# Layer-A attention: scores and value products as three-pass float32r matmuls on high and low parts

A Trainium2 kernel in raw Bass, reviewed for correctness before it was run.

## The reference

~~~python
import math
import jax
import jax.numpy as jnp
from jax import lax
import numpy as np
D_MODEL = 2048
BATCH = 1
SEQ = 256
DEPTH = 2
N_HEADS = 16
HEAD_DIM = D_MODEL // N_HEADS
BRANCH = N_HEADS * HEAD_DIM
PLE_DIM = 256
ROPE_THETA = 10000.0
SB_Q_BLOCK = 128
MOBA_BLOCK = 256
MOBA_TOPK = 3
MOBA_Q_CHUNK = 64
N_A = DEPTH // 2
N_B = DEPTH - N_A
DEEPNORM_ALPHA = (2.0 * DEPTH) ** 0.25
DEEPNORM_BETA = (8.0 * DEPTH) ** -0.25
LN_EPS = 1e-5
NEG_BIG = -1e30
kernel_name = 'yoco_stickbreak_moba_hybrid'
def layer_norm(x, g, b):
    xf = x.astype(jnp.float32)
    mu = jnp.mean(xf, axis=-1, keepdims=True)
    var = jnp.mean(jnp.square(xf - mu), axis=-1, keepdims=True)
    return ((xf - mu) * lax.rsqrt(var + LN_EPS)).astype(x.dtype) * g + b
def split_heads(t):
    b, s, _ = t.shape
    return t.reshape(b, s, N_HEADS, HEAD_DIM).transpose(0, 2, 1, 3)
def merge_heads(t):
    b, h, s, d = t.shape
    return t.transpose(0, 2, 1, 3).reshape(b, s, h * d)
def rope(t, pos):
    half = HEAD_DIM // 2
    inv_freq = ROPE_THETA ** (-jnp.arange(half, dtype=jnp.float32) / half)
    ang = pos.astype(jnp.float32)[:, None] * inv_freq[None, :]
    cos = jnp.cos(ang).astype(t.dtype)
    sin = jnp.sin(ang).astype(t.dtype)
    t1, t2 = t[..., :half], t[..., half:]
    return jnp.concatenate([t1 * cos - t2 * sin, t2 * cos + t1 * sin], axis=-1)
def stick_breaking_attention(q, k, v):
    b, h, s, dh = q.shape
    n_blk = s // SB_Q_BLOCK
    scale = 1.0 / math.sqrt(dh)
    qb = q.reshape(b, h, n_blk, SB_Q_BLOCK, dh).transpose(2, 0, 1, 3, 4)
    key_pos = jnp.arange(s)
    def block(args):
        qi, i = args
        t_idx = i * SB_Q_BLOCK + jnp.arange(SB_Q_BLOCK)
        z = jnp.einsum('bhqd,bhkd->bhqk', qi, k).astype(jnp.float32) * scale
        past = key_pos[None, :] < t_idx[:, None]
        log_beta = jax.nn.log_sigmoid(z)
        log_1m_beta = jnp.where(past, jax.nn.log_sigmoid(-z), 0.0)
        tail = lax.cumsum(log_1m_beta, axis=3, reverse=True) - log_1m_beta
        w = jnp.where(past, jnp.exp(log_beta + tail), 0.0)
        return jnp.einsum('bhqk,bhkd->bhqd', w.astype(v.dtype), v)
    out = lax.map(block, (qb, jnp.arange(n_blk)))
    return out.transpose(1, 2, 0, 3, 4).reshape(b, h, s, dh)
def moba_attention(q, k, v, k_mean):
    b, h, s, dh = q.shape
    sp = k.shape[2]
    nb = sp // MOBA_BLOCK
    k_top = min(MOBA_TOPK, nb)
    scale = 1.0 / math.sqrt(dh)
    qp = jnp.pad(q, ((0, 0), (0, 0), (0, sp - s), (0, 0)))
    kb = k.reshape(b, h, nb, MOBA_BLOCK, dh)
    vb = v.reshape(b, h, nb, MOBA_BLOCK, dh)
    n_chunks = sp // MOBA_Q_CHUNK
    qc = qp.reshape(b, h, n_chunks, MOBA_Q_CHUNK, dh).transpose(2, 0, 1, 3, 4)
    b_idx = jnp.arange(b)[:, None, None, None]
    h_idx = jnp.arange(h)[None, :, None, None]
    blk_ids = jnp.arange(nb)
    rank = jnp.arange(k_top)
    key_off = jnp.arange(MOBA_BLOCK)
    n_sel = k_top * MOBA_BLOCK
    def chunk(args):
        qi, c = args
        t_idx = c * MOBA_Q_CHUNK + jnp.arange(MOBA_Q_CHUNK)
        own = (c * MOBA_Q_CHUNK) // MOBA_BLOCK
        gate = jnp.einsum('bhqd,bhnd->bhqn', qi, k_mean).astype(jnp.float32)
        gate = jnp.where(blk_ids < own, gate, NEG_BIG)
        _, sel = lax.top_k(gate, k_top)
        sel_ok = rank < own
        k_sel = kb[b_idx, h_idx, sel]
        v_sel = vb[b_idx, h_idx, sel]
        s_sel = jnp.einsum('bhqd,bhqnld->bhqnl', qi, k_sel).astype(jnp.float32) * scale
        s_sel = jnp.where(sel_ok[:, None], s_sel, NEG_BIG)
        k_own = lax.dynamic_index_in_dim(kb, own, axis=2, keepdims=False)
        v_own = lax.dynamic_index_in_dim(vb, own, axis=2, keepdims=False)
        s_own = jnp.einsum('bhqd,bhld->bhql', qi, k_own).astype(jnp.float32) * scale
        own_pos = own * MOBA_BLOCK + key_off
        s_own = jnp.where(own_pos[None, :] <= t_idx[:, None], s_own, NEG_BIG)
        scores = jnp.concatenate([s_sel.reshape(b, h, MOBA_Q_CHUNK, n_sel), s_own], axis=-1)
        probs = jax.nn.softmax(scores, axis=-1).astype(v.dtype)
        p_sel = probs[..., :n_sel].reshape(b, h, MOBA_Q_CHUNK, k_top, MOBA_BLOCK)
        p_own = probs[..., n_sel:]
        return (jnp.einsum('bhqnl,bhqnld->bhqd', p_sel, v_sel)
                + jnp.einsum('bhql,bhld->bhqd', p_own, v_own))
    out = lax.map(chunk, (qc, jnp.arange(n_chunks)))
    out = out.transpose(1, 2, 0, 3, 4).reshape(b, h, sp, dh)
    return out[:, :, :s]
def stick_breaking_layer(x, w_in, w_out):
    q, k, v, z = jnp.split(x @ w_in, 4, axis=-1)
    o = stick_breaking_attention(split_heads(q), split_heads(k), split_heads(v))
    return (merge_heads(o) * jax.nn.silu(z)) @ w_out
def shared_kv(x, ln_g, ln_b, w_kv, pos):
    xs = layer_norm(x, ln_g, ln_b)
    k, v = jnp.split(xs @ w_kv, 2, axis=-1)
    k = rope(split_heads(k), pos)
    v = split_heads(v)
    s = x.shape[1]
    sp = -(-s // MOBA_BLOCK) * MOBA_BLOCK
    pad = ((0, 0), (0, 0), (0, sp - s), (0, 0))
    k = jnp.pad(k, pad)
    v = jnp.pad(v, pad)
    b, h, _, dh = k.shape
    k_mean = k.reshape(b, h, sp // MOBA_BLOCK, MOBA_BLOCK, dh).mean(axis=3)
    return k, v, k_mean
def moba_layer(x, w_in, w_out, k, v, k_mean, pos):
    q, z = jnp.split(x @ w_in, 2, axis=-1)
    o = moba_attention(rope(split_heads(q), pos), k, v, k_mean)
    return (merge_heads(o) * jax.nn.silu(z)) @ w_out
def setup_inputs(seed: int = 0) -> dict:
    key = jax.random.key(seed)
    ks = jax.random.split(key, 13)
    f32 = jnp.float32
    def nrm(k, shape, scale):
        return jax.random.normal(k, shape, f32) * scale
    return {
        'x': nrm(ks[0], (BATCH, SEQ, D_MODEL), 1.0),
        'p': nrm(ks[1], (DEPTH, BATCH, SEQ, PLE_DIM), 1.0),
        'w_in_a': nrm(ks[2], (N_A, D_MODEL, 4 * BRANCH), D_MODEL ** -0.5),
        'w_out_a': nrm(ks[3], (N_A, BRANCH, D_MODEL), BRANCH ** -0.5 * DEEPNORM_BETA),
        'w_kv': nrm(ks[4], (D_MODEL, 2 * BRANCH), D_MODEL ** -0.5),
        'ln_kv_g': 1.0 + nrm(ks[5], (D_MODEL,), 0.02),
        'ln_kv_b': nrm(ks[6], (D_MODEL,), 0.02),
        'w_in_b': nrm(ks[7], (N_B, D_MODEL, 2 * BRANCH), D_MODEL ** -0.5),
        'w_out_b': nrm(ks[8], (N_B, BRANCH, D_MODEL), BRANCH ** -0.5 * DEEPNORM_BETA),
        'ln_g': 1.0 + nrm(ks[9], (DEPTH, D_MODEL), 0.02),
        'ln_b': nrm(ks[10], (DEPTH, D_MODEL), 0.02),
        'w_ple': nrm(ks[11], (DEPTH, PLE_DIM, D_MODEL), PLE_DIM ** -0.5),
        'w_ple_gate': nrm(ks[12], (DEPTH, D_MODEL, D_MODEL), D_MODEL ** -0.5),
    }
def reference(x, p, w_in_a, w_out_a, w_kv, ln_kv_g, ln_kv_b, w_in_b, w_out_b,
              ln_g, ln_b, w_ple, w_ple_gate):
    pos = jnp.arange(x.shape[1], dtype=jnp.int32)
    k_sh = v_sh = km_sh = None
    for i in range(DEPTH):
        if i < N_A:
            y = stick_breaking_layer(x, w_in_a[i], w_out_a[i])
        else:
            if i == N_A:
                k_sh, v_sh, km_sh = shared_kv(x, ln_kv_g, ln_kv_b, w_kv, pos)
            y = moba_layer(x, w_in_b[i - N_A], w_out_b[i - N_A], k_sh, v_sh, km_sh, pos)
        x = layer_norm(DEEPNORM_ALPHA * x + y, ln_g[i], ln_b[i])
        x = x + (p[i] @ w_ple[i]) * jax.nn.sigmoid(x @ w_ple_gate[i])
    return x
_drawn_inputs = setup_inputs
def setup_inputs(seed=0):
    import zlib
    import numpy as np
    out = dict(_drawn_inputs(seed))
    spreads = {}
    factors = {'ln_kv_g': 8.0, 'ln_kv_b': 8.0}
    for name, (base, spread) in spreads.items():
        noise = np.random.default_rng([zlib.crc32(name.encode()), seed]).standard_normal(out[name].shape)
        drawn = base * np.exp(spread * noise) if base else spread * noise
        out[name] = jnp.asarray(drawn.astype(out[name].dtype))
    for name, factor in factors.items():
        out[name] = (out[name] * factor).astype(out[name].dtype)
    return out
~~~

## The kernel before

This version passed the check below.

Parts that the change does not touch are left out, as marked.

~~~python
import math
from contextlib import ExitStack
import concourse.bass as bass
import numpy as np
from concourse import mybir
F32 = mybir.dt.float32
F32R = mybir.dt.float32r
BF16 = mybir.dt.bfloat16
ALU = mybir.AluOpType
ACT = mybir.ActivationFunctionType
AX = mybir.AxisListType
P = 128
NEG = -1e30
LN_EPS = 1e-5
COLS = 512
PIECE_K = 2
RAWS = 4
SPLITS = 8
WARM_UPS = 14
def build(nc, xt, x, pt, w_in_a, w_out_a, w_kv, w_in_b, w_out_b, w_ple, w_ple_gate,
          ln_rows, ln_cols, rope, out):
    D, T = xt.shape
    TT = T // P
    KT = D // P
    DH = P
    HG = COLS // DH
    G = D // COLS
    PC = KT // PIECE_K
    HALF = DH // 2
    LAYERS = w_ple.shape[0]
    ALPHA = (2.0 * LAYERS) ** 0.25
    SCALE = 1.0 / math.sqrt(DH)
    SC = 3 * P
    assert TT == 2 and PC == SPLITS and LAYERS == 2 and HG == 4 and G == 4
    N_QKVZ = 0
    N_OUT = [N_QKVZ + 4 * G * PC, 0]
    N_PLE = [N_OUT[0] + G * PC, 0]
    N_GATE = [N_PLE[0] + G, 0]
    N_Q = N_GATE[0] + G * PC
    N_Z = N_Q + G * PC
    N_KV = N_Z + G * PC
# ... lines 42 to 44 left out
    PIECES = N_GATE[1] + G * PC
    C_QKVZ = 0
    C_OUT = [C_QKVZ + 4 * G, 0]
    C_GATE = [C_OUT[0] + G, 0]
    C_Q = C_GATE[0] + G
    C_Z = C_Q + G
    C_KV = C_Z + G
    C_OUT[1] = C_KV + 2 * G
    C_GATE[1] = C_OUT[1] + G
    S_X = 0
    S_OUT = [PC, PC + 4 * G]
    S_GATE = [PC + G, PC + 5 * G]
    S_X2 = PC + 2 * G
    S_KV = PC + 3 * G
    FIRST_ROWS = PC - PIECE_K
    OUT_ORDER = ([(c, j) for c in (0, 1) for j in range(FIRST_ROWS)]
                 + [(c, j) for c in (0, 1) for j in range(FIRST_ROWS, PC)]
                 + [(c, j) for c in range(2, G) for j in range(PC)])
    with ExitStack() as ctx:
        def sb(name, shape, dt=F32):
            return ctx.enter_context(nc.sbuf_tensor(name, [P, *shape], dt))
        def sem(name):
            return ctx.enter_context(nc.semaphore(name))
        raw = sb("raw", [RAWS, PIECE_K, COLS])
        w_hi = sb("w_hi", [SPLITS, PIECE_K, COLS], F32R)
        w_lo = sb("w_lo", [SPLITS, PIECE_K, COLS], F32R)
        act0 = sb("act0", [2, KT, T], F32R)
        act1 = sb("act1", [2, KT, T], F32R)
        big0 = sb("big0", [TT * D])
        big1_at = nc.sbuf_base
        big1 = sb("big1", [TT * D])
        sp_parts = nc.alloc_sbuf_tensor_at("sp_parts", [P, 2, 2, 2, SC], F32R, offset=big1_at)
        heads = sb("heads", [3 * HG * T + 2 * 2 * SC])
        v_or_z = sb("v_or_z", [TT, COLS])
        stage = sb("stage", [HG * T])
        ident = sb("ident", [P])
        neg_upper = sb("neg_upper", [P], F32R)
        neg_ones = sb("neg_ones", [P], F32R)
        past = sb("past", [P])
        ident16 = sb("ident16", [P], BF16)
        not_past = sb("not_past", [P], BF16)
        future = sb("future", [P], BF16)
        cos_sin = sb("cos_sin", [2, TT, HALF])
        ln_col = sb("ln_col", [3, 2, KT])
        stats = sb("stats", [TT, G, 6])
        moments = sb("moments", [TT, 2])
        var_eps = sb("var_eps", [TT])
# ... lines 92 to 96 left out
        acc = ctx.enter_context(nc.psum_tensor("acc", [P, 4 * COLS], F32))
        aux = ctx.enter_context(nc.psum_tensor("aux", [P, 4 * COLS], F32))
        x2_spill = nc.dram_tensor("x2_spill", [T, D], F32).ap()
# ... lines 100 to 107 left out
        HT = HG * T
# ... lines 109 to 123 left out
        aux_kt = [aux[:, 0:HT].rearrange("p (k t) -> p k t", t=T),
                  aux[:, HT:2 * HT].rearrange("p (k t) -> p k t", t=T)]
        def acc_of(parity):
            if isinstance(parity, int):
                return acc[:, parity * 2 * COLS:(parity + 1) * 2 * COLS].rearrange(tokens, t=TT)
# ... lines 129 to 148 left out
        masks_done = sem("act_masks_done")
        hi_ready = sem("act_hi_ready")
        act_hi = sem("act_operand_hi")
        p_hi = sem("act_p_hi")
        qT_ready = sem("act_qT_ready")
        kT_ready = sem("act_kT_ready")
        abs_done = sem("act_abs_done")
        exp_done = sem("act_exp_done")
        ln_done = sem("act_ln_done")
        probs_raw = sem("act_probs_raw")
        w_ready = sem("act_w_ready")
        sp_hi = sem("act_sp_hi")
        sz_ready = sem("act_sz_ready")
        ple_evac = sem("act_ple_evac")
        sig_ready = sem("act_sig_ready")
        normed_1 = sem("act_normed_1")
        lo_ready = sem("dve_lo_ready")
        act_ready = sem("dve_operand_ready")
        p_ready = sem("dve_p_ready")
        chunk_evac = sem("dve_chunk_evac")
        tile_0_added = sem("dve_tile_0_added")
        sp_raw = sem("dve_sp_raw")
        sp_ready = sem("dve_sp_ready")
        sp_lo = sem("dve_sp_lo")
        gated = sem("dve_gated")
        rope_mul = sem("dve_rope_mul")
        roped = sem("dve_roped")
        neg_max_ready = sem("dve_neg_max_ready")
        inv_ready = sem("dve_inv_ready")
        probs_ready = sem("dve_probs_ready")
        stats_done = sem("dve_stats_done")
        moments_done = sem("dve_moments_done")
        var_done = sem("dve_var_done")
        shift_done = sem("dve_shift_done")
        normed_0 = sem("dve_normed_0")
        full_ready = sem("dve_full_ready")
        x2_sum = sem("dve_x2_sum")
        x2_ready = sem("dve_x2_ready")
        piece_used = sem("pe_piece_used")
        tile_0_done = sem("pe_tile_0_done")
        qT_psum = sem("pe_qT_psum")
        kT_psum = sem("pe_kT_psum")
        scores_ready = sem("pe_scores_ready")
# ... lines 192 to 251 left out
        def _(pool):
            for ap, value in ((ident[:, :], 0.0), (neg_upper_raw, -1.0), (neg_ones_raw, -1.0), (past[:, :], 1.0),
                              (not_past[:, :], 0.0), (future[:, :], 0.0), (minus_half[:, :], -0.5)):
                nc.gpsimd.memset(ap, value).then_inc(consts_done, 1)
            pool.wait_ge(consts_done, 7)
            for ap, op, fill, step, mult in ((ident[:, :], ALU.not_equal, 1.0, -1, 1),
                                             (neg_upper_raw, ALU.is_ge, 0.0, -1, 1),
# ... lines 259 to 261 left out
                nc.gpsimd.affine_select(out=ap, in_=ap, compare_op=op, fill=fill, base=0,
                                        pattern=[[step, P]], channel_multiplier=mult) \
                    .then_inc(consts_done, 1)
            pool.wait_ge(consts_done, 8)
            nc.gpsimd.tensor_copy(ident16[:, :], ident[:, :]).then_inc(consts_done, 1)
            def load_res(layer, src):
# ... lines 268 to 271 left out
            def load_p(layer):
                pool.dma_start(p_raw, pt[layer].rearrange("(k p) t -> p k t", p=P)).then_inc(p_landed, 16)
            def load_ln_rows(layer):
                for i, row in enumerate((gain, offset)):
                    pool.dma_start(row, ln_rows[layer, i:i + 1, :].broadcast_to((P, D))) \
                        .then_inc(ln_rows_landed, 16)
            def inverse_std(k):
                pool.wait_ge(var_done, k + 1)
                nc.gpsimd.tensor_tensor(rstd[:, :], var_eps[:, :], minus_half[:, :], ALU.pow) \
                    .then_inc(rstd_done, 1)
            def gain_and_offset(layer):
                pool.wait_ge(ln_rows_landed, 32 * (layer + 1))
                for c in range(G):
                    x1 = columns(res[layer], c)
                    row = lambda r: r[:, c * COLS:(c + 1) * COLS].unsqueeze(1).broadcast_to((P, TT, COLS))
                    pool.wait_ge(lnT_psum, (2 * G if layer else 0) + c + 1)
                    nc.gpsimd.tensor_tensor(x1, x1, row(gain), ALU.mult).then_inc(gained, 1)
                    pool.wait_ge(gained, layer * G + c + 1)
                    nc.gpsimd.tensor_tensor(x1, x1, row(offset), ALU.add).then_inc(x1_ready, 1)
            pool.wait_ge(act_ready, PC)
            pool.wait_ge(masks_done, 1)
            pool.wait_ge(piece_used, 1)
            load_p(0)
            pool.dma_start(cos_sin[:, :, :, :], rope).then_inc(tables_landed, 16)
            pool.dma_start(ln_col[:, :, :, :], ln_cols).then_inc(tables_landed, 16)
            pool.wait_ge(cum_ready, 2 * G)
            load_res(0, x)
            pool.wait_ge(act_ready, S_OUT[0] + G)
            load_ln_rows(0)
            inverse_std(0)
            gain_and_offset(0)
            with pool.Fori(0, G) as c:
                pool.wait_ge(x2_ready, c + 1)
                pool.dma_start(x2_spill[:, bass.ts(c, COLS)].rearrange("(t p) n -> p t n", p=P),
                               columns(res[0], c)).then_inc(x2_spilled, 16)
            inverse_std(1)
            with pool.Fori(0, G) as g:
                pool.wait_ge(qT_ready, g + (G + 1))
                pool.wait_ge(scores_ready, g * 2 + 2 * G)
                nc.gpsimd.tensor_copy(qT[:, :, :], quarter(q_all, g)).then_inc(q_group_ready, 1)
            pool.wait_ge(q_group_ready, G)
            pool.wait_ge(x2_spilled, 16 * G)
            load_res(1, x2_spill)
            pool.wait_ge(act_ready, S_KV + G)
            load_p(1)
            pool.wait_ge(act_ready, S_OUT[1] + G)
            load_ln_rows(1)
            inverse_std(2)
            gain_and_offset(1)
        @block.scalar
        def _(act):
            def split(n, r):
                act.wait_ge(w_landed[r % RAWS], n * 4 + (16 - 4 * (r % RAWS)))
                if not isinstance(n, int) or n >= SPLITS:
                    act.wait_ge(piece_used, n - SPLITS + 1)
                nc.scalar.activation(w_hi[:, r], raw[:, r % RAWS], ACT.Copy).then_inc(hi_ready, 1)
            def pieces(n, base, after=None, count=PC, before=None):
                for j in range(count):
                    for step in (before or {}).get(j, ()):
                        step()
                    if not isinstance(n, int) or n + j + SPLITS < PIECES:
                        split(n + (j + SPLITS), (base + j) % SPLITS)
                    for step in (after or {}).get(j, ()):
                        step()
            def operand_hi(dst, src, c):
                nc.scalar.activation(quarter(dst[:, 0], c), src, ACT.Copy).then_inc(act_hi, 1)
            def copy_qT(k, dst):
                act.wait_ge(qT_psum, k + 1)
                nc.scalar.activation(dst, aux_kt[0], ACT.Copy, scale=SCALE).then_inc(qT_ready, 1)
            def copy_kT(k):
                act.wait_ge(kT_psum, k + 1)
                nc.scalar.activation(kT, aux_kt[1], ACT.Copy).then_inc(kT_ready, 1)
            def exp_abs(k, b):
                act.wait_ge(scores_ready, k * 2 + (b + 1))
                nc.scalar.activation(prob[:, b], scores_of(b), ACT.Abs).then_inc(abs_done, 1)
                act.wait_ge(abs_done, k * 2 + (b + 1))
                nc.scalar.activation(prob[:, b], prob[:, b], ACT.Exp, scale=-1.0).then_inc(exp_done, 1)
            def log_1p(k):
                for b in range(2):
                    act.wait_ge(exp_done, k * 2 + (b + 1))
                    nc.scalar.activation(prob[:, b], prob[:, b], ACT.Ln, bias=1.0).then_inc(ln_done, 1)
            def softplus_hi(k, b):
                act.wait_ge(sp_ready, k * 2 + (b + 1))
                nc.scalar.activation(sp_parts[:, 0, b], prob[:, b], ACT.Copy).then_inc(sp_hi, 1)
            def stick_weights(k, b):
                act.wait_ge(cum_ready, k * 2 + (b + 1))
                nc.scalar.activation(prob[:, b], scores_of(b), ACT.Exp).then_inc(w_ready, 1)
            def silu_z(k, dst, src):
                act.wait_ge(zT_psum, k + 1)
                nc.scalar.activation(dst, src, ACT.Silu).then_inc(sz_ready, 1)
            def gated_hi(k, c):
                act.wait_ge(gated, k + 1)
# ... lines 364 to 367 left out
            def softmax_exp(k, b):
                act.wait_ge(neg_max_ready, (k - G) * 2 + (b + 1))
                for t in range(TT):
                    for h in range(2):
                        lo, hi = (0, P) if t == 0 else (P, SC)
                        i = 2 * t + h
                        last = nc.scalar.activation(prob[:, b, h, lo:hi], aux_b[:, 2 * b + h, lo:hi], ACT.Exp,
                                                    bias=neg_max[:, b, i:i + 1],
                                                    accum_out=row_sum[:, b, i:i + 1])
                last.then_inc(probs_raw, 1)
            def copy_probsT(k, b):
                act.wait_ge(probsT_psum, (k - G) * 2 + (b + 1))
                nc.scalar.activation(prob[:, b], scores_of(b), ACT.Copy).then_inc(w_ready, 1)
            for j in range(PC):
                act.wait_ge(x_landed[j], 16)
                part = slice(PIECE_K * j, PIECE_K * (j + 1))
                nc.scalar.activation(act0[:, 0, part], x_raw[:, part], ACT.Copy).then_inc(act_hi, 1)
                split(j, j)
            act.wait_ge(consts_done, 13)
            nc.scalar.activation(neg_upper[:, :], neg_upper_raw, ACT.Copy)
            nc.scalar.activation(neg_ones[:, :], neg_ones_raw, ACT.Copy).then_inc(masks_done, 1)
            def after_k(k):
                return {4: [lambda: copy_qT(k, qT)]}
            def after_v(k):
                return {2: [lambda: copy_kT(k)], 4: [lambda: exp_abs(k, 0)],
                        5: [lambda: exp_abs(k, 1), lambda: log_1p(k)],
                        6: [lambda: softplus_hi(k, 0)], 7: [lambda: softplus_hi(k, 1)]}
            def after_z(k):
                return {2: [lambda: stick_weights(k, 0)], 3: [lambda: stick_weights(k, 1)]}
            def gate_group(k):
                return {2: [lambda: silu_z_group(k)], 3: [lambda: gated_hi(k, k)]}
            pieces(0, 0)
            pieces(PC, 0, after_k(0))
            with act.Fori(0, G - 1) as g:
                n = g * (4 * PC) + 2 * PC
                pieces(n, 0, after_v(g))
                pieces(n + PC, 0, after_z(g))
                pieces(n + 2 * PC, 0, gate_group(g))
                pieces(n + 3 * PC, 0, after_k(g + 1))
            pieces(N_OUT[0] - 2 * PC, 0, after_v(G - 1))
            pieces(N_OUT[0] - PC, 0, after_z(G - 1))
            def split_p(layer):
                act.wait_ge(p_landed, 16 * (layer + 1))
                act.wait_ge(piece_used, N_OUT[layer])
                nc.scalar.activation(p_act[:, 0], p_raw, ACT.Copy).then_inc(p_hi, 1)
            def ple_out(layer, c):
                act.wait_ge(piece_used, N_PLE[layer] + c + 1)
                src = (aux if c < 2 else acc)[:, (c % 2) * 2 * COLS:(c % 2 + 1) * 2 * COLS]
                nc.scalar.activation(columns(ple[layer], c), src.rearrange(tokens, t=TT), ACT.Copy) \
                    .then_inc(ple_evac, 1)
            def normalise(k, src, dst):
                act.wait_ge(shift_done, k + 1)
                nc.scalar.activation(dst[:, 1], src[:, 1], ACT.Identity, bias=shift[:, 1:2],
                                     scale=rstd[:, 1:2]).then_inc(normed_1, 1)
            def full_hi(k, c):
                act.wait_ge(full_ready, k + 1)
                operand_hi(act0, stage_kt, c)
            def sigmoid_gate(layer, c, parity):
                act.wait_ge(piece_used, c * PC + (N_GATE[layer] + PC))
                if not isinstance(c, int) or c + layer > 0:
                    act.wait_ge(x2_ready, c + layer * G)
                if layer == 0 and not isinstance(c, int):
                    act.wait_ge(x2T_psum, c)
                nc.scalar.activation(stage_tn, acc_of(parity), ACT.Sigmoid).then_inc(sig_ready, 1)
            def x2_hi(c):
                act.wait_ge(x2T_psum, c + 1)
                operand_hi(act1, aux_kt[0], c)
            def out_ple_gate(layer, after_out):
# ... lines 436 to 451 left out
                if layer:
                    for t in range(TT):
                        act.wait_ge(*((tile_0_done, LAYERS + 1) if t == 0 else (piece_used, PIECES)))
                        act.wait_ge(x2_ready, 2 * G - 1)
                        nc.scalar.activation(stage_tn[:, t], acc_of((G - 1) % 2)[:, t], ACT.Sigmoid) \
# ... lines 457 to 484 left out
        def _(dve):
            def split(n, r):
                dve.wait_ge(hi_ready, n + 1)
                nc.vector.tensor_tensor(w_lo[:, r], raw[:, r % RAWS], w_hi[:, r].bitcast(F32), ALU.subtract) \
                    .then_inc(lo_ready, 1)
            def pieces(n, base, after=None, count=PC, before=None):
                for j in range(count):
                    for step in (before or {}).get(j, ()):
# ... lines 493 to 495 left out
                    for step in (after or {}).get(j, ()):
                        step()
            def operand_lo(s, dst, src, c):
                dve.wait_ge(act_hi, s + 1)
                nc.vector.tensor_tensor(quarter(dst[:, 1], c), src, quarter(dst[:, 0], c).bitcast(F32),
                                        ALU.subtract).then_inc(act_ready, 1)
            def evacuate(n_end, parity, dst):
                dve.wait_ge(piece_used, n_end)
                nc.vector.tensor_scalar(dst, acc_of(parity), 1.0, None, ALU.mult).then_inc(chunk_evac, 1)
            def softplus(k, b):
                dve.wait_ge(ln_done, k * 2 + (b + 1))
                nc.vector.scalar_tensor_tensor(out=prob[:, b], in0=scores_of(b), scalar=0.0, in1=prob[:, b],
                                               op0=ALU.max, op1=ALU.add).then_inc(sp_raw, 1)
                dve.wait_ge(sp_raw, k * 2 + (b + 1))
                for h in range(2):
                    diagonal = prob[:, b, h].rearrange("p (s c) -> p s c", c=P)[:, 0:3:2]
                    last = nc.vector.tensor_tensor(diagonal, diagonal,
                                                   past[:, :].unsqueeze(1).broadcast_to((P, 2, P)), ALU.mult)
                last.then_inc(sp_ready, 1)
            def softplus_lo(k, b):
                dve.wait_ge(sp_hi, k * 2 + (b + 1))
                nc.vector.tensor_tensor(sp_parts[:, 1, b], prob[:, b], sp_parts[:, 0, b].bitcast(F32),
                                        ALU.subtract).then_inc(sp_lo, 1)
            def gate_group(k, c, sz):
                dve.wait_ge(sz_ready, k + 1)
                dve.wait_ge(pv_done, k * 2 + 2)
                o = aux[:, :].rearrange("p (b s n) -> p b s n", b=2, s=2)[:, :, 0]
                nc.vector.tensor_tensor(gt.rearrange("p (b h) t -> p b (h t)", b=2), o,
                                        sz.rearrange("p (b h) t -> p b (h t)", b=2), ALU.mult).then_inc(gated, 1)
            def gated_lo(k, c, s):
                operand_lo(s, act1, gt, c)
            for j in range(PC):
                dve.wait_ge(act_hi, j + 1)
                part = slice(PIECE_K * j, PIECE_K * (j + 1))
                nc.vector.tensor_tensor(act0[:, 1, part], x_raw[:, part], act0[:, 0, part].bitcast(F32),
                                        ALU.subtract).then_inc(act_ready, 1)
                split(j, j)
            def chunk_end(n, parity, dst):
                return {PC - 1: [lambda: evacuate(n + PC, parity, dst)]}
            def v_steps(k, n):
                return {5: [lambda: softplus(k, 0)], 6: [lambda: softplus(k, 1)],
                        7: [lambda: softplus_lo(k, 0), lambda: evacuate(n + PC, 0, vn_a)]}
            def z_steps(k, n):
                return {0: [lambda: softplus_lo(k, 1)]} | chunk_end(n, 1, zn_a)
            def gate_steps(k):
                return {2: [lambda: gate_group(k, k, gt)], 3: [lambda: gated_lo(k, k, k + S_OUT[0])]}
            dve.wait_ge(consts_done, 13)
            pieces(0, 0, chunk_end(0, 0, qn))
            pieces(PC, 0, chunk_end(PC, 1, kn))
            with dve.Fori(0, G - 1) as g:
                n = g * (4 * PC) + 2 * PC
                pieces(n, 0, v_steps(g, n))
                pieces(n + PC, 0, z_steps(g, n + PC))
                pieces(n + 2 * PC, 0, gate_steps(g) | chunk_end(n + 2 * PC, 0, qn))
                pieces(n + 3 * PC, 0, chunk_end(n + 3 * PC, 1, kn))
            n = N_OUT[0] - 2 * PC
            pieces(n, 0, v_steps(G - 1, n))
            pieces(n + PC, 0, z_steps(G - 1, n + PC))
            def add_residual(layer, c, used):
                dve.wait_ge(piece_used, N_OUT[layer] + used)
                dve.wait_ge(res_landed[c], 16 * (layer + 1))
                r = columns(res[layer], c)
                nc.vector.scalar_tensor_tensor(out=r, in0=r, scalar=ALPHA, in1=acc_of(c % 2),
                                               op0=ALU.mult, op1=ALU.add).then_inc(chunk_evac, 1)
                dve.wait_ge(chunk_evac, C_OUT[layer] + c + 1)
                statistics(r, c)
            def add_last_residual(layer):
# ... lines 563 to 565 left out
                for t, (done, count, added) in enumerate((
# ... lines 567 to 569 left out
                    nc.vector.scalar_tensor_tensor(out=r[:, t], in0=r[:, t], scalar=ALPHA, in1=acc_of(c % 2)[:, t],
                                                   op0=ALU.mult, op1=ALU.add).then_inc(added, 1)
                    dve.wait_ge(added, layer + 1 if t == 0 else C_OUT[layer] + G)
                    stat = nc.vector.bn_stats(stats[:, t, c, :], r[:, t])
# ... lines 574 to 579 left out
            def find_shift(k):
# ... lines 581 to 584 left out
                dve.wait_ge(moments_done, k + 1)
                nc.vector.tensor_scalar(var_eps[:, :], moments[:, :, 1], LN_EPS, None, ALU.add).then_inc(var_done, 1)
                dve.wait_ge(rstd_done, k + 1)
                nc.vector.scalar_tensor_tensor(out=shift[:, :], in0=moments[:, :, 0], scalar=-1.0, in1=rstd[:, :],
                                               op0=ALU.mult, op1=ALU.mult).then_inc(shift_done, 1)
                dve.wait_ge(shift_done, k + 1)
            def normalise(src, dst):
                nc.vector.tensor_scalar(dst[:, 0], src[:, 0], rstd[:, 0:1], shift[:, 0:1],
                                        ALU.mult, ALU.add).then_inc(normed_0, 1)
            def full_quarter(k, c, pair, which, s):
                dve.wait_ge(lnT_psum, k + 1)
# ... lines 596 to 609 left out
            def add_ple(layer, c):
# ... lines 611 to 613 left out
                dve.wait_ge(ple_evac, G * (layer + 1))
                nc.vector.tensor_tensor(stage_tn, stage_tn, columns(ple[layer], c), ALU.mult).then_inc(chunk_evac, 1)
                dve.wait_ge(chunk_evac, c + (C_GATE[layer] + 1))
                dve.wait_ge(x1_ready, e + 1)
                if layer:
                    nc.vector.tensor_tensor(r, r, stage_tn, ALU.add).then_inc(x2_ready, 1)
                else:
                    nc.vector.tensor_tensor(stage_tn, r, stage_tn, ALU.add).then_inc(x2_sum, 1)
                    dve.wait_ge(x2_sum, e + 1)
                    nc.vector.tensor_scalar(r, stage_tn, 1.0, None, ALU.mult).then_inc(x2_ready, 1)
                    statistics(stage_tn, c)
            def x2_lo(c):
                operand_lo(c + S_X2, act1, aux_kt[0], c)
            def out_ple_gate(layer, after_out):
# ... lines 628 to 646 left out
                if layer:
# ... lines 648 to 650 left out
                    for t in range(TT):
                        r, gate = columns(res[1], c)[:, t], stage_tn[:, t]
                        dve.wait_ge(sig_ready, 2 * G + t)
                        nc.vector.tensor_tensor(gate, gate, columns(ple[1], c)[:, t], ALU.mult) \
                            .then_inc(chunk_evac, 1)
                        dve.wait_ge(chunk_evac, C_GATE[1] + G + t)
                        nc.vector.tensor_tensor(r, r, gate, ALU.add).then_inc(x2_ready, 1)
            out_ple_gate(0, gate_steps(G - 1))
            def rotate(n_end, parity):
                dve.wait_ge(piece_used, n_end)
                src = acc_of(parity).rearrange("p t (h d) -> p t h d", d=DH)
                first, second = src[:, :, :, 0:HALF], src[:, :, :, HALF:DH]
                cos, sin = (cos_sin[:, i].unsqueeze(2).broadcast_to((P, TT, HG, HALF)) for i in range(2))
                nc.vector.tensor_tensor(roped_out[:, :, :, 0:HALF], first, cos, ALU.mult)
                nc.vector.tensor_tensor(roped_out[:, :, :, HALF:DH], second, cos, ALU.mult)
                nc.vector.tensor_tensor(rope_tmp[:, :, :, 0:HALF], second, sin, ALU.mult).then_inc(rope_mul, 1)
                nc.vector.tensor_tensor(rope_tmp[:, :, :, HALF:DH], first, sin, ALU.mult).then_inc(chunk_evac, 1)
            def rotate_end(k, c_evac):
                dve.wait_ge(rope_mul, k + 1)
                dve.wait_ge(chunk_evac, c_evac)
                nc.vector.tensor_tensor(roped_out[:, :, :, 0:HALF], roped_out[:, :, :, 0:HALF],
                                        rope_tmp[:, :, :, 0:HALF], ALU.subtract)
# ... lines 673 to 726 left out
        def _(pe):
            def piece(n, r, operand, tiles, out_banks, first, final, by_token=False):
                pe.wait_ge(lo_ready, n + 1)
                order = [(i, t) for i in range(PIECE_K) for t in range(TT)]
                for i, t in sorted(order, key=lambda it: it[1]) if by_token else order:
# ... lines 732 to 737 left out
                    if by_token and t == 0 and end:
                        mm.then_inc(tile_0_done, 1)
                mm.then_inc(piece_used, 1)
            def chunk(n, base, operand, parity, c, quarters=None, after=None, last=False):
                if not isinstance(c, int) or c >= 2:
                    pe.wait_ge(chunk_evac, c - 1)
                for j in range(PC):
                    if quarters == S_X:
# ... lines 746 to 750 left out
                    for step in (after or {}).get(j, ()):
                        step()
            def transposes(src, dst, signal):
                for i in range(HG):
                    for t in range(TT):
                        mm = nc.tensor.transpose(dst[:, i, t * P:(t + 1) * P], src[:, t, i * P:(i + 1) * P],
                                                 ident[:, :])
                mm.then_inc(signal, 1)
            def q_turn(k, c):
                pe.wait_ge(chunk_evac, c + 1)
                if not isinstance(k, int) or k > 0:
                    pe.wait_ge(gated, k)
                transposes(qn, aux_kt[0], qT_psum)
            def k_turn(k, c):
                pe.wait_ge(chunk_evac, c + 1)
                transposes(kn, aux_kt[1], kT_psum)
            def key_scores(k, b):
                pe.wait_ge(qT_ready, k + 1)
                pe.wait_ge(kT_ready, k + 1)
                for h in (2 * b, 2 * b + 1):
                    s = aux_b[:, h]
                    nc.tensor.matmul(s[:, 0:T], kT[:, h, 0:P], qT[:, h, :], start=True, stop=True,
                                     skip_group_check=True)
                    mm = nc.tensor.matmul(s[:, T:SC], kT[:, h, P:T], qT[:, h, P:T], start=False, stop=True,
                                          skip_group_check=True)
                mm.then_inc(scores_ready, 1)
            def cumulate(k, b):
                pe.wait_ge(sp_lo, k * 2 + (b + 1))
                for i, h in enumerate((2 * b, 2 * b + 1)):
                    s, (hi, lo) = aux_b[:, h], (sp_parts[:, part, b, i] for part in range(2))
                    for dst, lhs, rhs in ((s[:, 0:SC], neg_upper, hi), (s[:, 0:SC], neg_upper, lo),
                                          (s[:, P:T], neg_ones, hi[:, T:SC]), (s[:, P:T], neg_ones, lo[:, T:SC]),
                                          (s[:, 0:P], ident16, not_past[:, :]),
                                          (s[:, T:SC], ident16, not_past[:, :])):
                        mm = nc.tensor.matmul(dst, lhs[:, :], rhs, start=False, stop=True,
                                              skip_group_check=True)
                mm.then_inc(cum_ready, 1)
            def weigh_values(k, b, v, v_chunk):
                pe.wait_ge(w_ready, k * 2 + (b + 1))
                pe.wait_ge(chunk_evac, v_chunk + 1)
                for i in range(2):
                    head = slice((2 * b + i) * P, (2 * b + i + 1) * P)
                    o, w = aux_b[:, 2 * b, i * T:(i + 1) * T], prob[:, b, i]
                    nc.tensor.matmul(o, v[:, 0, head], w[:, 0:T], start=(i == 0), stop=True,
                                     skip_group_check=True)
                    mm = nc.tensor.matmul(o[:, P:T], v[:, 1, head], w[:, T:SC], start=False, stop=True,
                                          skip_group_check=True)
                mm.then_inc(pv_done, 1)
            def z_turn(k, c):
                pe.wait_ge(chunk_evac, c + 1)
                for i in range(HG):
                    for t in range(TT):
                        bank = aux_b[:, 2 * (i // 2) + 1]
                        at = (i % 2) * T + t * P
                        mm = nc.tensor.transpose(bank[:, at:at + P], zn_a[:, t, i * P:(i + 1) * P], ident[:, :])
                mm.then_inc(zT_psum, 1)
            def after_k(k, c):
                return {4: [lambda: q_turn(k, c - 1)]}
            def after_v(k, c):
                return {2: [lambda: k_turn(k, c - 1)], 4: [lambda: key_scores(k, 0)],
                        5: [lambda: key_scores(k, 1)]}
            def after_z(k, c):
                return {2: [lambda: cumulate(k, 0)], 3: [lambda: cumulate(k, 1)],
                        6: [lambda: weigh_values(k, 0, vn_a, c - 1)],
                        7: [lambda: weigh_values(k, 1, vn_a, c - 1)]}
            def z_step(k, c):
                return {2: [lambda: z_turn(k, c)]}
            pe.wait_ge(consts_done, 3)
            for _ in range(WARM_UPS):
                nc.tensor.matmul(aux[:, 0:P], neg_ones_raw, neg_ones_raw, start=True, stop=True)
            pe.wait_ge(consts_done, 13)
            chunk(0, 0, act0, 0, 0, quarters=S_X)
            chunk(PC, 0, act0, 1, 1, after=after_k(0, 1))
            pe.wait_ge(masks_done, 1)
            with pe.Fori(0, G - 1) as g:
                n = g * (4 * PC) + 2 * PC
                c = g * 4 + 2
# ... lines 828 to 838 left out
            def out_projection(layer, after_out):
                for i, (c, j) in enumerate(OUT_ORDER):
                    n = N_OUT[layer] + i
                    if j == 0:
                        pe.wait_ge(chunk_evac, C_OUT[layer] + c - 1)
                    if c == 0 and j % 2 == 0:
                        pe.wait_ge(act_ready, S_OUT[layer] + j // 2 + 1)
# ... lines 846 to 849 left out
            def ple_and_gate(layer):
# ... lines 851 to 859 left out
                for c in range(G):
                    n = N_PLE[layer] + c
                    if c >= 2:
                        pe.wait_ge(chunk_evac, C_OUT[layer] + c + 1)
                    banks = acc_of(c % 2) if c >= 2 else \
                        aux[:, c * 2 * COLS:(c + 1) * 2 * COLS].rearrange(tokens, t=TT)
# ... lines 866 to 888 left out
            def q_turn_b(c):
# ... lines 890 to 892 left out
                else:
                    pe.wait_ge(qT_ready, c + G)
                transposes(roped_rows, aux_kt[0], qT_psum)
            def z_turn_b(c):
                pe.wait_ge(chunk_evac, c + (C_Z + 1))
                pe.wait_ge(sz_ready, c + G)
                transposes(v_or_z, aux_kt[0], zT_psum)
# ... lines 900 to 903 left out
            def query_scores(k, b):
                pe.wait_ge(kT_ready, k + 1)
                pe.wait_ge(q_group_ready, (k - G) + 1)
                for h in (2 * b, 2 * b + 1):
                    s, first = aux_b[:, h], True
                    for dst, lhs, rhs in ((s[:, 0:P], qT[:, h, 0:P], kT[:, h, 0:P]),
# ... lines 910 to 913 left out
                        first = False
                mm.then_inc(scores_ready, 1)
            def probs_turn(k, b):
                pe.wait_ge(probs_ready, (k - G) * 2 + (b + 1))
                for i in range(2):
                    for s in range(3):
                        mm = nc.tensor.transpose(aux_b[:, 2 * b + i, s * P:(s + 1) * P],
                                                 prob[:, b, i, s * P:(s + 1) * P], ident[:, :])
                mm.then_inc(probsT_psum, 1)
            chunk(N_Q, N_Q, act1, 0, C_Q, quarters=S_X2,
                  after={2: [lambda: x2_turn(G - 1)], 6: [lambda: ln_step(0)]})
# ... lines 925 to 930 left out
            def after_v_b(k):
                return {2: [lambda: k_turn_b(k)], 4: [lambda: query_scores(k, 0)],
                        5: [lambda: query_scores(k, 1)]}
            def after_k_b(k, v_chunk):
                v = v_or_z
                return {0: [lambda: probs_turn(k, 0)], 1: [lambda: probs_turn(k, 1)],
# ... lines 937 to 949 left out
def kernel(x, p, w_in_a, w_out_a, w_kv, ln_kv_g, ln_kv_b, w_in_b, w_out_b, ln_g, ln_b, w_ple, w_ple_gate):
# ... lines 951 to 974 left out
    args = [nc.dram_tensor(f"in_{n}", a.shape, mybir.dt.from_np(a.dtype), kind="ExternalInput").ap()
            for n, a in arrays.items()]
    out = nc.dram_tensor("out", (seq, d), F32, kind="ExternalOutput").ap()
# ... lines 978 to 981 left out
~~~

## The change

The stick-breaking layer's score and value matmuls for the first key tile move from float32 operands to three float32r passes: high·high, high·low and low·high. ScalarE writes the rounded high parts of the queries, keys, values and weights, and VectorE subtracts to get the low parts. The new operands reuse `big1` and `v_or_z`, so no SBUF is added. The second key tile keeps its float32 matmul, and the residual load now waits for the last value product.

~~~diff
--- before.py
+++ after.py
@@ -72,11 +72,16 @@
         act1 = sb("act1", [2, KT, T], F32R)
         big0 = sb("big0", [TT * D])
         big1_at = nc.sbuf_base
         big1 = sb("big1", [TT * D])
+        q_parts = nc.alloc_sbuf_tensor_at("q_parts", [P, 2, HG, T], F32R, offset=big1_at)
+        k_parts = nc.alloc_sbuf_tensor_at("k_parts", [P, 2, HG, P], F32R, offset=big1_at + 4 * 2 * HG * T)
         sp_parts = nc.alloc_sbuf_tensor_at("sp_parts", [P, 2, 2, 2, SC], F32R, offset=big1_at)
+        w_parts = nc.alloc_sbuf_tensor_at("w_parts", [P, 2, 2, 2, T], F32R, offset=big1_at)
         heads = sb("heads", [3 * HG * T + 2 * 2 * SC])
+        v_or_z_at = nc.sbuf_base
         v_or_z = sb("v_or_z", [TT, COLS])
+        v_parts = nc.alloc_sbuf_tensor_at("v_parts", [P, 2, COLS], F32R, offset=v_or_z_at)
         stage = sb("stage", [HG * T])
         ident = sb("ident", [P])
         neg_upper = sb("neg_upper", [P], F32R)
         neg_ones = sb("neg_ones", [P], F32R)
@@ -157,8 +162,12 @@
         ln_done = sem("act_ln_done")
         probs_raw = sem("act_probs_raw")
         w_ready = sem("act_w_ready")
         sp_hi = sem("act_sp_hi")
+        q_hi = sem("act_q_hi")
+        k_hi = sem("act_k_hi")
+        v_hi = sem("act_v_hi")
+        weights_hi = sem("act_weights_hi")
         sz_ready = sem("act_sz_ready")
         ple_evac = sem("act_ple_evac")
         sig_ready = sem("act_sig_ready")
         normed_1 = sem("act_normed_1")
@@ -169,8 +178,12 @@
         tile_0_added = sem("dve_tile_0_added")
         sp_raw = sem("dve_sp_raw")
         sp_ready = sem("dve_sp_ready")
         sp_lo = sem("dve_sp_lo")
+        q_lo = sem("dve_q_lo")
+        k_lo = sem("dve_k_lo")
+        v_lo = sem("dve_v_lo")
+        weights_lo = sem("dve_weights_lo")
         gated = sem("dve_gated")
         rope_mul = sem("dve_rope_mul")
         roped = sem("dve_roped")
         neg_max_ready = sem("dve_neg_max_ready")
@@ -293,9 +306,9 @@
             pool.wait_ge(piece_used, 1)
             load_p(0)
             pool.dma_start(cos_sin[:, :, :, :], rope).then_inc(tables_landed, 16)
             pool.dma_start(ln_col[:, :, :, :], ln_cols).then_inc(tables_landed, 16)
-            pool.wait_ge(cum_ready, 2 * G)
+            pool.wait_ge(pv_done, 2 * G)
             load_res(0, x)
             pool.wait_ge(act_ready, S_OUT[0] + G)
             load_ln_rows(0)
             inverse_std(0)
@@ -337,8 +350,23 @@
                 nc.scalar.activation(quarter(dst[:, 0], c), src, ACT.Copy).then_inc(act_hi, 1)
             def copy_qT(k, dst):
                 act.wait_ge(qT_psum, k + 1)
                 nc.scalar.activation(dst, aux_kt[0], ACT.Copy, scale=SCALE).then_inc(qT_ready, 1)
+            def q_copies(k):
+                act.wait_ge(qT_psum, k + 1)
+                nc.scalar.activation(q_parts[:, 0], aux_kt[0], ACT.Copy, scale=SCALE).then_inc(q_hi, 1)
+                nc.scalar.activation(qT[:, :, P:T], aux_kt[0][:, :, P:T], ACT.Copy, scale=SCALE).then_inc(qT_ready, 1)
+            def k_copies(k):
+                act.wait_ge(kT_psum, k + 1)
+                nc.scalar.activation(k_parts[:, 0], aux_kt[1][:, :, 0:P], ACT.Copy).then_inc(k_hi, 1)
+                nc.scalar.activation(kT[:, :, P:T], aux_kt[1][:, :, P:T], ACT.Copy).then_inc(kT_ready, 1)
+            def values_hi(k):
+                act.wait_ge(piece_used, k * (4 * PC) + 3 * PC)
+                nc.scalar.activation(v_parts[:, 0], acc_of(0)[:, 0], ACT.Copy).then_inc(v_hi, 1)
+            def stick_weights_hi(k, b):
+                act.wait_ge(w_ready, k * 2 + (b + 1))
+                act.wait_ge(cum_ready, k * 2 + 2)
+                nc.scalar.activation(w_parts[:, 0, b], prob[:, b, :, 0:T], ACT.Copy).then_inc(weights_hi, 1)
             def copy_kT(k):
                 act.wait_ge(kT_psum, k + 1)
                 nc.scalar.activation(kT, aux_kt[1], ACT.Copy).then_inc(kT_ready, 1)
             def exp_abs(k, b):
@@ -386,15 +414,17 @@
             act.wait_ge(consts_done, 13)
             nc.scalar.activation(neg_upper[:, :], neg_upper_raw, ACT.Copy)
             nc.scalar.activation(neg_ones[:, :], neg_ones_raw, ACT.Copy).then_inc(masks_done, 1)
             def after_k(k):
-                return {4: [lambda: copy_qT(k, qT)]}
+                return {4: [lambda: q_copies(k)]}
             def after_v(k):
-                return {2: [lambda: copy_kT(k)], 4: [lambda: exp_abs(k, 0)],
+                return {2: [lambda: k_copies(k)], 4: [lambda: exp_abs(k, 0)],
                         5: [lambda: exp_abs(k, 1), lambda: log_1p(k)],
-                        6: [lambda: softplus_hi(k, 0)], 7: [lambda: softplus_hi(k, 1)]}
+                        6: [lambda: softplus_hi(k, 0)], 7: [lambda: softplus_hi(k, 1), lambda: values_hi(k)]}
             def after_z(k):
-                return {2: [lambda: stick_weights(k, 0)], 3: [lambda: stick_weights(k, 1)]}
+                return {2: [lambda: stick_weights(k, 0)],
+                        3: [lambda: stick_weights(k, 1), lambda: stick_weights_hi(k, 0)],
+                        4: [lambda: stick_weights_hi(k, 1)]}
             def gate_group(k):
                 return {2: [lambda: silu_z_group(k)], 3: [lambda: gated_hi(k, k)]}
             pieces(0, 0)
             pieces(PC, 0, after_k(0))
@@ -511,8 +541,25 @@
                     diagonal = prob[:, b, h].rearrange("p (s c) -> p s c", c=P)[:, 0:3:2]
                     last = nc.vector.tensor_tensor(diagonal, diagonal,
                                                    past[:, :].unsqueeze(1).broadcast_to((P, 2, P)), ALU.mult)
                 last.then_inc(sp_ready, 1)
+            def queries_lo(k):
+                dve.wait_ge(q_hi, k + 1)
+                nc.vector.scalar_tensor_tensor(out=q_parts[:, 1], in0=aux_kt[0], scalar=SCALE,
+                                               in1=q_parts[:, 0].bitcast(F32), op0=ALU.mult, op1=ALU.subtract) \
+                    .then_inc(q_lo, 1)
+            def keys_lo(k):
+                dve.wait_ge(k_hi, k + 1)
+                nc.vector.tensor_tensor(k_parts[:, 1], aux_kt[1][:, :, 0:P], k_parts[:, 0].bitcast(F32),
+                                        ALU.subtract).then_inc(k_lo, 1)
+            def values_lo(k):
+                dve.wait_ge(v_hi, k + 1)
+                nc.vector.tensor_tensor(v_parts[:, 1], acc_of(0)[:, 0], v_parts[:, 0].bitcast(F32),
+                                        ALU.subtract).then_inc(v_lo, 1)
+            def stick_weights_lo(k, b):
+                dve.wait_ge(weights_hi, k * 2 + (b + 1))
+                nc.vector.tensor_tensor(w_parts[:, 1, b], prob[:, b, :, 0:T], w_parts[:, 0, b].bitcast(F32),
+                                        ALU.subtract).then_inc(weights_lo, 1)
             def softplus_lo(k, b):
                 dve.wait_ge(sp_hi, k * 2 + (b + 1))
                 nc.vector.tensor_tensor(sp_parts[:, 1, b], prob[:, b], sp_parts[:, 0, b].bitcast(F32),
                                         ALU.subtract).then_inc(sp_lo, 1)
@@ -531,24 +578,30 @@
                                         ALU.subtract).then_inc(act_ready, 1)
                 split(j, j)
             def chunk_end(n, parity, dst):
                 return {PC - 1: [lambda: evacuate(n + PC, parity, dst)]}
+            def k_steps(k, n):
+                return {4: [lambda: queries_lo(k)]} | chunk_end(n, 1, kn)
             def v_steps(k, n):
-                return {5: [lambda: softplus(k, 0)], 6: [lambda: softplus(k, 1)],
-                        7: [lambda: softplus_lo(k, 0), lambda: evacuate(n + PC, 0, vn_a)]}
+                return {2: [lambda: keys_lo(k)], 5: [lambda: softplus(k, 0)], 6: [lambda: softplus(k, 1)],
+                        7: [lambda: softplus_lo(k, 0), lambda: values_lo(k), lambda: evacuate_v(n)]}
+            def evacuate_v(n):
+                dve.wait_ge(piece_used, n + PC)
+                nc.vector.tensor_scalar(vn_a[:, 1], acc_of(0)[:, 1], 1.0, None, ALU.mult).then_inc(chunk_evac, 1)
             def z_steps(k, n):
-                return {0: [lambda: softplus_lo(k, 1)]} | chunk_end(n, 1, zn_a)
+                return {0: [lambda: softplus_lo(k, 1)], 3: [lambda: stick_weights_lo(k, 0)],
+                        4: [lambda: stick_weights_lo(k, 1)]} | chunk_end(n, 1, zn_a)
             def gate_steps(k):
                 return {2: [lambda: gate_group(k, k, gt)], 3: [lambda: gated_lo(k, k, k + S_OUT[0])]}
             dve.wait_ge(consts_done, 13)
             pieces(0, 0, chunk_end(0, 0, qn))
-            pieces(PC, 0, chunk_end(PC, 1, kn))
+            pieces(PC, 0, k_steps(0, PC))
             with dve.Fori(0, G - 1) as g:
                 n = g * (4 * PC) + 2 * PC
                 pieces(n, 0, v_steps(g, n))
                 pieces(n + PC, 0, z_steps(g, n + PC))
                 pieces(n + 2 * PC, 0, gate_steps(g) | chunk_end(n + 2 * PC, 0, qn))
-                pieces(n + 3 * PC, 0, chunk_end(n + 3 * PC, 1, kn))
+                pieces(n + 3 * PC, 0, k_steps(g + 1, n + 3 * PC))
             n = N_OUT[0] - 2 * PC
             pieces(n, 0, v_steps(G - 1, n))
             pieces(n + PC, 0, z_steps(G - 1, n + PC))
             def add_residual(layer, c, used):
@@ -763,15 +816,20 @@
                 transposes(qn, aux_kt[0], qT_psum)
             def k_turn(k, c):
                 pe.wait_ge(chunk_evac, c + 1)
                 transposes(kn, aux_kt[1], kT_psum)
+            def three_passes(dst, lhs, rhs, start):
+                for i, (a, b) in enumerate(((0, 0), (0, 1), (1, 0))):
+                    nc.tensor.matmul(dst, lhs(a), rhs(b), start=start and i == 0, stop=True,
+                                     skip_group_check=True)
             def key_scores(k, b):
                 pe.wait_ge(qT_ready, k + 1)
                 pe.wait_ge(kT_ready, k + 1)
+                pe.wait_ge(q_lo, k + 1)
+                pe.wait_ge(k_lo, k + 1)
                 for h in (2 * b, 2 * b + 1):
                     s = aux_b[:, h]
-                    nc.tensor.matmul(s[:, 0:T], kT[:, h, 0:P], qT[:, h, :], start=True, stop=True,
-                                     skip_group_check=True)
+                    three_passes(s[:, 0:T], lambda i, h=h: k_parts[:, i, h], lambda i, h=h: q_parts[:, i, h], True)
                     mm = nc.tensor.matmul(s[:, T:SC], kT[:, h, P:T], qT[:, h, P:T], start=False, stop=True,
                                           skip_group_check=True)
                 mm.then_inc(scores_ready, 1)
             def cumulate(k, b):
@@ -784,8 +842,19 @@
                                           (s[:, T:SC], ident16, not_past[:, :])):
                         mm = nc.tensor.matmul(dst, lhs[:, :], rhs, start=False, stop=True,
                                               skip_group_check=True)
                 mm.then_inc(cum_ready, 1)
+            def weigh_values_a(k, b, v_chunk):
+                pe.wait_ge(weights_lo, k * 2 + (b + 1))
+                pe.wait_ge(v_lo, k + 1)
+                pe.wait_ge(chunk_evac, v_chunk + 1)
+                for i in range(2):
+                    head = slice((2 * b + i) * P, (2 * b + i + 1) * P)
+                    o = aux_b[:, 2 * b, i * T:(i + 1) * T]
+                    three_passes(o, lambda part: v_parts[:, part, head], lambda part: w_parts[:, part, b, i], i == 0)
+                    mm = nc.tensor.matmul(o[:, P:T], vn_a[:, 1, head], prob[:, b, i, T:SC], start=False, stop=True,
+                                          skip_group_check=True)
+                mm.then_inc(pv_done, 1)
             def weigh_values(k, b, v, v_chunk):
                 pe.wait_ge(w_ready, k * 2 + (b + 1))
                 pe.wait_ge(chunk_evac, v_chunk + 1)
                 for i in range(2):
@@ -810,10 +879,10 @@
                 return {2: [lambda: k_turn(k, c - 1)], 4: [lambda: key_scores(k, 0)],
                         5: [lambda: key_scores(k, 1)]}
             def after_z(k, c):
                 return {2: [lambda: cumulate(k, 0)], 3: [lambda: cumulate(k, 1)],
-                        6: [lambda: weigh_values(k, 0, vn_a, c - 1)],
-                        7: [lambda: weigh_values(k, 1, vn_a, c - 1)]}
+                        6: [lambda: weigh_values_a(k, 0, c - 1)],
+                        7: [lambda: weigh_values_a(k, 1, c - 1)]}
             def z_step(k, c):
                 return {2: [lambda: z_turn(k, c)]}
             pe.wait_ge(consts_done, 3)
             for _ in range(WARM_UPS):
~~~

## The check

The check is the build for the chip, then a run in the instruction-level simulator with its race detector on. The run must end, and the outputs must be finite and agree with the reference within bounds. The ways it can end:

A. it passes
B. a data race: two accesses to the same memory (SBUF, PSUM or DRAM) that nothing orders, a PSUM bank conflict among them
C. a semaphore race: a wait that different increments can meet, or an increment or clear that is not ordered with a wait and can change what the wait sees
D. deadlock or hang: instructions wait on each other for ever, whether the build finds the cycle, the simulator stops, or the run times out
E. NaN or inf turns up in an output or on the way
F. wrong values: finite, but they differ from the reference by more than the check allows
G. a read of memory that was never written or still holds another tile's data, or an access out of bounds
H. the build refuses the kernel: no space, an operand or instruction that the hardware rules do not allow, or a check of the builder such as low-precision accumulation
I. the chip stops the program with an error

## The review, before the run

**Least trusted: ScalarE and VectorE reads of `aux` after the transposes.**
- `q_copies` issues two activations. The first reads all of `aux_kt[0]` and raises `q_hi`. The second reads `aux_kt[0][:, :, P:T]` and raises `qT_ready`.
- `queries_lo` waits only for `dve.wait_ge(q_hi, k + 1)` and then reads all of `aux_kt[0]`. Nothing orders it against the second activation.
- With T = 256 and HG = 4, `aux_kt[0]` is banks 0–1 of `aux`, and both reads cover all 128 partitions of both banks.
- `k_copies` and `keys_lo` repeat this on banks 2–3. Their columns there are disjoint (`P:T` against `0:P`), but the banks are the same.
- The Trainium skill's PSUM page counts a ScalarE read against a VectorE read of one bank and quadrant as a collision, even on disjoint columns, and says colliding readers mostly get wrong data.
- The overlap is likely in time too: the second copy follows the first directly, and `q_hi` releases VectorE as that copy starts.
- The visible old code avoids this. `operand_lo` waits for `act_hi`, and ScalarE does not read that source again. Waiting on `qT_ready`/`kT_ready`, or issuing the high copy second, would close it.
- The open question is whether the detector counts two reads as a bank conflict.

**`big1` aliases, in floats per partition.** `q_parts` is 0–2048, `k_parts` 2048–3072, `sp_parts` 0–3072 and `w_parts` 0–2048, all inside 4096.
- `softplus_hi(k, 0)` overwrites 0–768, which includes head 2 of the high queries. ScalarE has already passed `exp_abs(k, 1)`, so `scores_ready` reached 2k+2 and both `key_scores` calls are done. Safe.
- `softplus_lo` waits for `sp_hi`, so it inherits that order. Safe.
- `stick_weights_hi` overwrites `sp_parts` only after `act.wait_ge(cum_ready, k * 2 + 2)`. `stick_weights_lo` follows through `weights_hi`. Safe.
- The next `q_copies` waits for `qT_psum`, which TensorE raises after the previous `weigh_values_a`. Safe.
- `load_res(0, x)` now waits for `pv_done` 2·G = 8, after the last read of `w_parts`. Safe.

**Values.** `values_hi` waits for `piece_used` 32k+24, the end of the V chunk (120 for k = 3).
- `values_lo` waits for `v_hi`. `evacuate_v` follows on VectorE and raises `chunk_evac` once, so bank 0 of `acc` is not rewritten early.
- `evacuate_v` reads bank 1 while ScalarE has used only bank 0.
- `v_parts` is rewritten only after a later `piece_used`, behind the old TensorE reads.
- `v_or_z` appears free in layer A. The `vn_a` definition is hidden, so a small doubt remains.

**Counts and deadlock.** Each of `q_hi`, `q_lo`, `k_hi`, `k_lo`, `v_hi`, `v_lo` rises once per group. `weights_hi` and `weights_lo` rise twice.
- `qT_ready`, `kT_ready` and `chunk_evac` keep their old totals, so later waits still match.
- At V step 7, VectorE waits for ScalarE's `softplus_hi(k, 1)`. That needs `softplus(k, 1)`, already issued at VectorE step 6, so there is no cycle.
- Z steps 3 and 4 feed TensorE steps 6 and 7. Safe.

**Written bits.** In `key_scores` only the first pass has `start=True`. Columns `T:SC` are then overwritten and later accumulate.
- In `weigh_values_a` only head i = 0 starts the bank, and head 1 meets cleared bits. Safe.

**Uninitialised reads.** The first halves of `qT`, `kT` and `vn_a` are no longer written in layer A, and nothing shown reads them there. Layer B rewrites `qT` and `kT` whole.

**Build and shapes.** Both operands of the new passes are F32R, written through F32R outputs. Each VectorE subtraction has at most one PSUM input, and the slices agree in shape. The lambdas are called at once, so they capture the right `b`, `i` and `head`.

**Numerics.** Only the low·low product is dropped, and `queries_lo` applies `SCALE` before subtracting. This should hold within bounds.

Chances: A 37%, B 51%, C 1%, D 2%, E 1%, F 3%, G 2%, H 2%, I 1%.
Forecast: B.

## The result

The version failed with a data race.

~~~text
PsumBankConflict: PSUM bank conflict (core 0): DVE READ(aux) and the earlier Activation READ(aux) both use PSUM bank 4, partitions 0-31, and nothing orders them: the earlier instruction is Activation instruction #33 and engine DVE is only synchronized with Activation instructions through #32. Two engines may not access one 2048-byte PSUM bank within the same 32-partition quadrant at the same time, reads included and whether or not their bytes overlap (here partitions 0-127 on Activation and 0-127 on DVE): the bank is one single-ported RAM per partition and the hardware does not arbitrate. On trn2 the NEFF runs to completion and NRT reports TRAINIUM_NC_ERROR_TYPE_PSUM_COLLISION (NRT_EXEC_COMPLETED_WITH_ERR, code 1004), a colliding read can return corrupted data and a colliding Activation or DVE write is mostly dropped; measured for every pairing of a PE write, an Activation read or write and a DVE read or write in one block, clean across quadrants and across banks. Order the two with a semaphore wait, or put them on different banks. (neuron-cc's scheduler fences such pairs, in a pass concourse does not run; Tile serializes the accesses to each PSUM bank.)
Prior Instruction I-1131 : ACT Activation out=[dt.float32@heads_set+1152:[[4608, 128], [256, 4], [1, 128]]] in=[dt.float32@aux_set+128:[[2048, 128], [256, 4], [1, 128]], 0, 0.08838834764831843, 0] func=ActivationFunctionType.Copy  update:S[act_qT_ready]++1
Current Instruction I-2781 : DVE TensorScalarPtr wait:S[act_q_hi]>=1 out=[dt.float32r@q_parts_49_set+1024:[[2048, 128], [1, 1024]]] in=[dt.float32@aux_set:[[2048, 128], [1, 1024]], 0.08838834764831843, dt.float32@q_parts_49_set:[[2048, 128], [1, 1024]]] op0=AluOpType.mult reverse0=False op1=AluOpType.subtract reverse1=False apply_transpose=False is_tensor_scalar_addr=False is_scalar_tensor_tensor=True is_tensor_tensor_scan=False negate_second_output=False  update:S[dve_q_lo]++1
~~~

## The repair

A later version passed the same check. Against the failing version:

~~~diff
--- before.py
+++ after.py
@@ -347,24 +347,24 @@
                     for step in (after or {}).get(j, ()):
                         step()
             def operand_hi(dst, src, c):
                 nc.scalar.activation(quarter(dst[:, 0], c), src, ACT.Copy).then_inc(act_hi, 1)
             def copy_qT(k, dst):
                 act.wait_ge(qT_psum, k + 1)
                 nc.scalar.activation(dst, aux_kt[0], ACT.Copy, scale=SCALE).then_inc(qT_ready, 1)
             def q_copies(k):
                 act.wait_ge(qT_psum, k + 1)
+                nc.scalar.activation(qT[:, :, P:T], aux_kt[0][:, :, P:T], ACT.Copy, scale=SCALE).then_inc(qT_ready, 1)
                 nc.scalar.activation(q_parts[:, 0], aux_kt[0], ACT.Copy, scale=SCALE).then_inc(q_hi, 1)
-                nc.scalar.activation(qT[:, :, P:T], aux_kt[0][:, :, P:T], ACT.Copy, scale=SCALE).then_inc(qT_ready, 1)
             def k_copies(k):
                 act.wait_ge(kT_psum, k + 1)
+                nc.scalar.activation(kT[:, :, P:T], aux_kt[1][:, :, P:T], ACT.Copy).then_inc(kT_ready, 1)
                 nc.scalar.activation(k_parts[:, 0], aux_kt[1][:, :, 0:P], ACT.Copy).then_inc(k_hi, 1)
-                nc.scalar.activation(kT[:, :, P:T], aux_kt[1][:, :, P:T], ACT.Copy).then_inc(kT_ready, 1)
             def values_hi(k):
                 act.wait_ge(piece_used, k * (4 * PC) + 3 * PC)
                 nc.scalar.activation(v_parts[:, 0], acc_of(0)[:, 0], ACT.Copy).then_inc(v_hi, 1)
             def stick_weights_hi(k, b):
                 act.wait_ge(w_ready, k * 2 + (b + 1))
                 act.wait_ge(cum_ready, k * 2 + 2)
                 nc.scalar.activation(w_parts[:, 0, b], prob[:, b, :, 0:T], ACT.Copy).then_inc(weights_hi, 1)
             def copy_kT(k):
                 act.wait_ge(kT_psum, k + 1)
~~~

## Why

The fault is the order of the two ScalarE copies in `q_copies`, together with the semaphore that VectorE waits for. The first copy, into `q_parts[:, 0]`, reads all of `aux_kt[0]` and raises `q_hi`. The second, into `qT[:, :, P:T]`, reads `aux_kt[0][:, :, P:T]` and raises `qT_ready`. `queries_lo` waits only with `dve.wait_ge(q_hi, k + 1)` and then reads all of `aux_kt[0]`. That wait covers the first copy and says nothing of the second.

The message fits this exactly.
- The wait `act_q_hi>=1` places it at k = 0, in the piece run before the loop, `pieces(PC, 0, after_k(0))`.
- Before the two copies, ScalarE issues 8 copies into `act0` and 8 splits (16), two mask copies (18), 8 splits in `pieces(0, 0)` (26), and splits for j = 0 to 4 (31).
- The copy that raises `q_hi` is therefore number 32, and the one that raises `qT_ready` is number 33.
- The tool says that DVE is synchronized through #32 and that the unordered earlier instruction is #33.

The geometry agrees. `acc` has 4 · 512 floats per partition, which is four banks, so bank 4 is the first bank of `aux` if `acc` was placed first. `aux_kt[0]` is 1024 floats, two banks. The printed ScalarE input starts at `aux_set+128` and takes 128 elements at a step of 256, four times. The DVE input is 1024 contiguous elements from `aux_set`. Both span partitions 0–127, so they meet in every quadrant of both banks.

No data dependence is broken, because both instructions read `aux` and write different SBUF tensors. What is refused is unordered use of one bank and quadrant by two engines.

`k_copies` and `keys_lo` have the same shape. `k_hi` is raised by the copy of columns `0:P`, the copy of `P:T` follows, and VectorE waits for `k_hi` alone. The key pair reads two column ranges in the same two banks, disjoint in bytes but not in banks, while the query pair overlaps in bytes too. The printed run reports only the query pair, so no report for the key pair is shown.

The repair swaps the two lines in each function, so the copy VectorE waits for is now the function's last ScalarE read of that bank pair. The Trainium skill's PSUM page calls the ScalarE queue strict FIFO and says an engine-attached increment fires on completion. So `q_hi` at k + 1 now means that both query copies are finished, and `k_hi` likewise for the keys. The next ScalarE reads there, in `exp_abs`, wait for `scores_ready`, which TensorE raises only after `pe.wait_ge(q_lo, k + 1)` and `pe.wait_ge(k_lo, k + 1)`.

This cures the fault and does not merely silence the check: the two engines really are ordered. The swap in `q_copies` removes the printed conflict. The swap in `k_copies` removes the matching one. The repair changes nothing else. Semaphore totals stay the same.

The evidence does not settle whether the query swap alone would have failed next at the keys, since no run with only one swap is shown. Making VectorE wait for `qT_ready` and `kT_ready` instead should also work, but it is not run.

## On a chip

Yes, very likely: the Trainium skill's PSUM page measured ScalarE-read against VectorE-read of one bank and quadrant as `PSUM_COLLISION` (status 1004), with colliding readers mostly returning wrong data. Here that could corrupt the low part of the queries or the second-tile queries, if the two reads overlap in time, which the code makes likely because `q_hi` releases VectorE just as the second copy follows. This rests on that page and the code; no chip run is shown.

## The review in hindsight

The review was right, and its first suspicion was the fault. The deciding step was: "`queries_lo` waits only for `dve.wait_ge(q_hi, k + 1)` and then reads all of `aux_kt[0]`. Nothing orders it against the second activation." It matched each semaphore to the one instruction that raises it and did not treat `q_hi` as covering the whole function. It also extended the pattern to the keys, and one of the two cures it offered, "issuing the high copy second", is the repair that passed.

Its one weak point is the 37% left on passing, for the question "whether the detector counts two reads as a bank conflict". The skill page it cited includes reads against reads, so the hazard itself was settled; only the checker's coverage was open.

## What to carry to other kernels

When one engine issues several reads of a PSUM bank and another engine is then released to read it in the same quadrant, the wait must cover the last of those reads that is not itself held until the other engine's read is done, not just the one whose result is needed. For each cross-engine PSUM access, list every access by the other engine to that bank and quadrant and check that each is ordered before or after it, reads and disjoint columns included. A change that splits one PSUM evacuation into a high copy, a low subtraction and a side copy deserves this check at every site.
